# A change to a kernel

A Trainium2 kernel in raw Bass. Each change is traced through the code before it is run; then its result is given, and at the end why.

## The inputs

From the reference program:

~~~python
D_MODEL = 1024
BATCH = 1
SEQ = 256
DEPTH = 2
CHUNK = 64
Q_BLOCK = 128
HEAD_DIM = 64
ROPE_DIM = HEAD_DIM // 4
ROPE_THETA = 500000.0
RMS_EPS = 1e-6
A_HEADS = D_MODEL // (2 * HEAD_DIM)
A_WIDTH = A_HEADS * HEAD_DIM
B_HEADS = D_MODEL // (4 * HEAD_DIM)
B_QK_WIDTH = B_HEADS * 2 * HEAD_DIM
B_VDIM = 2 * HEAD_DIM
B_WIDTH = B_HEADS * B_VDIM
C_WIDTH = D_MODEL // 2
CONV_W = 3
D_HEADS = D_MODEL // (2 * HEAD_DIM)
D_WIDTH = D_HEADS * HEAD_DIM
D_LEFT_CHUNKS = 8
D_BAND = (D_LEFT_CHUNKS + 1) * CHUNK
REL_CLIP = 128
X_HEADS = 4
X_HEAD_DIM = D_MODEL // X_HEADS
N_MEM = 256
D_FF = 2816
N_EVEN = (DEPTH + 1) // 2
N_ODD = DEPTH // 2
EVEN_SIZES = (A_WIDTH, A_WIDTH, A_WIDTH, A_HEADS, B_QK_WIDTH, B_QK_WIDTH, B_WIDTH)
ODD_SIZES = (C_WIDTH, C_WIDTH, C_WIDTH, D_WIDTH, D_WIDTH, D_WIDTH)
EVEN_IN = 3 * A_WIDTH + A_HEADS + 2 * B_QK_WIDTH + B_WIDTH
ODD_IN = 3 * C_WIDTH + 3 * D_WIDTH
EVEN_MIX = A_WIDTH + B_WIDTH
ODD_MIX = C_WIDTH + D_WIDTH
RET_HEADS = 4
def setup_inputs(seed=0):
    out = dict(first_inputs(seed))
    for name, value in second_inputs(seed + 1).items():
        if name != "x":
            out[name + "_2"] = value
    return out
def setup_inputs(seed=0):
    import zlib
    import numpy as np
    out = dict(_drawn_inputs(seed))
    spreads = {}
    factors = {'odd_qk_gains': 8.0,
     'x_qk_gains': 4.244,
     'gla_b_a_2': 17.194,
     'ffn_post_norm_2': 2.785,
     'ffn_pre_norm_2': 3.062,
     'gla_w_a2_2': 2.703,
     'mix_norm_2': 2.764}
    for name, (base, spread) in spreads.items():
        noise = np.random.default_rng([zlib.crc32(name.encode()), seed]).standard_normal(out[name].shape)
        drawn = base * np.exp(spread * noise) if base else spread * noise
        out[name] = jnp.asarray(drawn.astype(out[name].dtype))
    for name, factor in factors.items():
        out[name] = (out[name] * factor).astype(out[name].dtype)
    return out
~~~

## The kernel

This version passes the check below. Parts that the changes do not touch are left out, as marked.

~~~python
from collections import namedtuple
from contextlib import ExitStack
import numpy as np
import concourse.bass as bass
from concourse import mybir
F32 = mybir.dt.float32
F32R = mybir.dt.float32r
I32 = mybir.dt.int32
ALU = mybir.AluOpType
ACT = mybir.ActivationFunctionType
AX = mybir.AxisListType
P = 128
T = 256
D = 1024
KB = D // P
# ... lines 16 to 21 stand in the diff
GATE, UP, OTHER = range(3)
RING = 4
BANKS = 4
class Stages:
    pass
class Progress:
# ... lines 28 to 34 stand in the diff
        self.gen = 0
        self.fill = 0
        self.head = 0
        self.rot = 0
        self.att = 0
# ... lines 40 to 50 left out
    for name, width in ([(f"ln{l}{j}", 8) for l in range(2) for j in range(5)]
                        + [("pre0", 8), ("pre1", 8), ("mix0", 8), ("mix1", 8), ("post0", 8), ("post1", 8), ("final", 8)]
                        + [("even", 4), ("odd", 2), ("subln", 1), ("x0", 4), ("x1", 4), ("conv", 12),
                           ("ba", 4), ("fb", 1)]):
# ... lines 55 to 57 left out
def plan_stream(io):
    loads, units, outs, lin = [], [], [], {}
    slot, holder = 0, [None] * RING
    def add(name, chunks, rows, mode, src, need, frees=lambda c: OTHER, width=CW, row0=0):
        nonlocal slot
        u0, o0, halves = len(units), len(outs), width // P
        for c, (w, col) in enumerate(chunks):
            if mode == "T" and slot % 2:
                slot = (slot + 1) % RING
            for k0 in range(row0, rows, 8):
                nk = min(8, rows - k0)
                loads.append((w[k0 * P:(k0 + nk) * P, col:col + width].rearrange("(k p) n -> p k n", p=P), nk, width))
                for half in range(halves):
                    out = o0 + halves * c + half
                    first, last = k0 == row0, k0 + nk == rows
                    if last:
                        outs.append((len(units), frees(c)))
                    i = len(units)
                    units.append(Unit(len(loads) - 1, half, k0, nk, first, last, out, mode, src,
                                      need if src != "hid" else HB * need + k0 + nk, slot, holder[slot],
                                      i + 2 if mode == "T" and half == 0 else i + 1))
                    holder[slot] = units[-1].held
                    slot = (slot + 1) % RING
        lin[name] = Linear(u0, len(units), o0, len(outs))
    def cols(w, c0, n):
        return [(w, c0 + c) for c in range(0, n, CW)]
    gen, fill = 0, 0
# ... lines 85 to 89 left out
    def project(w, *parts):
        for name, c0, width in parts:
            add(name, cols(w, c0, width), KB, "T" if name in VALUES else "F", "hn", gen)
    for n in range(2):
        def fused(w):
            return [x for c in range(0, FF, CW) for x in ((w, c), (w, FF + c))]
        kv = io["x_w_kv"][n]
# ... lines 97 to 104 stand in the diff
            w, wo = io["odd_w_in"][0], io["odd_w_out"][0]
            project(w, ("dq", 1536, 512), ("dk", 2048, 512), ("dv", 2560, 512))
            add("memk1", cols(kv, 0, D), KB, "F", "mn", fill)
            project(w, ("cb", 0, 512), ("cc", 512, 512), ("ch", 1024, 512))
        add(f"memv{n}", cols(kv, D, D), KB, "T", "mn", fill)
        gen, fill = gen + 1, fill + 1
# ... lines 111 to 138 left out
def build(nc, io, out):
# ... lines 140 to 142 left out
    for _, kind in outs:
# ... lines 144 to 151 left out
    with ExitStack() as ctx:
        def sb(name, shape, dt=F32):
            return ctx.enter_context(nc.sbuf_tensor(name, shape, dt))
        def sem(name):
            return ctx.enter_context(nc.semaphore(name))
# ... lines 157 to 168 left out
        keep = sb("keep", [P, 16, T])
        prob = sb("prob", [P, 3, 2, T])
        probT = sb("probT", [P, 2, 2, T])
# ... lines 172 to 175 left out
        hidf = sb("hidf", [P, 2, T])
# ... lines 177 to 182 left out
        work = sb("work", [P, 2 * HB, T])
        ident, ones, ones64, perm_rope, perm_ret = (mats[:, i, :] for i in range(5))
        reverse = mats[:, 6, :]
# ... lines 186 to 188 left out
        wide = ctx.enter_context(nc.psum_tensor("wide", [P, 4, 512], F32))
# ... lines 190 to 194 left out
        silu_done, hid_mul, hid_hi_ready, hid_lo_ready = sem("silu_done"), sem("hid_mul"), sem("hid_hi_ready"), sem("hid_lo_ready")
        squares_added = sem("squares_added")
        squares, sums_done, std_done, normed = sem("squares"), sem("sums_done"), sem("std_done"), sem("normed")
        const_in, mats_in, mem_in, x_in = sem("const_in"), sem("mats_in"), sem("mem_in"), sem("x_in")
        dve_chain, act_chain, pool_chain = sem("dve_chain"), sem("act_chain"), sem("pool_chain")
        head_sq, head_sums, head_std, head_normed = sem("head_sq"), sem("head_sums"), sem("head_std"), sem("head_normed")
        rot_done, rot_added = sem("rot_done"), sem("rot_added")
        scores, biased, expd, probs, turned, turned_copied = (
            sem("scores"), sem("biased"), sem("expd"), sem("probs"), sem("turned"), sem("turned_copied"))
        attended, att_out = sem("attended"), sem("att_out")
# ... lines 205 to 210 stand in the diff
        ret_s, ret_p, ret_o, ret_copied = sem("ret_s"), sem("ret_p"), sem("ret_o"), sem("ret_copied")
        gla_mm, gla_dve, gla_act = sem("gla_mm"), sem("gla_dve"), sem("gla_act")
        mean_off, mean_sums, mean_act, mean_normed = sem("mean_off"), sem("mean_sums"), sem("mean_act"), sem("mean_normed")
        final_out = sem("final_out")
        inverted = sem("inverted")
        keys_sq, keys_added, keys_scaled, keys_sums, keys_std = (
            sem("keys_sq"), sem("keys_added"), sem("keys_scaled"), sem("keys_sums"), sem("keys_std"))
        query_sq, query_sums, query_std = sem("query_sq"), sem("query_sums"), sem("query_std")
        band_in, band_turned, band_masked = sem("band_in"), sem("band_turned"), sem("band_masked")
# ... lines 220 to 222 left out
        def vals(a, nb):
            return work[:, a:a + nb, :].rearrange("p b t -> p (b t)").rearrange("p (i n) -> p i n", i=2)
        dest = {"aq": 16, "ak": 20, "bq": 24, "bk": 28, "av": 32, "bv": 36,
                "dq": 16, "dk": 20, "cb": 24, "cc": 28, "ch": 32, "dv": 36,
                "rq": 16, "rk": 20, "rg": 24, "eq": 28, "ek": 32, "rv": 36, "ev": 40,
# ... lines 228 to 257 stand in the diff
                return [i for name in names for i in range(lin[name].u0, lin[name].u1)]
            def project(*names):
                s.project(span(*names))
# ... lines 261 to 266 left out
            def head(src, nb, per, gain, before=(), after=()):
                s.head_norm(c, src, nb, per, gain, before, after)
                c.head += 1
            def spread(ids, steps=11):
# ... lines 271 to 273 left out
                    lists.append(ids[taken:upto])
                    taken = upto
# ... lines 276 to 282 stand in the diff
            def mean(nb, per, gate, before=()):
                s.mean_norm(c, nb, per, gate, before)
# ... lines 285 to 294 left out
            for n in range(2):
# ... lines 296 to 299 left out
                residual(f"down{2 * n}", 0.5, f"ln{n}1")
# ... lines 301 to 308 stand in the diff
                    head(work[:, 24:32, :], 8, 64, [("even", 2)] * 4 + [("even", 3)] * 4, bv[0:2], bv[2:4] + memv[0:2])
                    rotate(work[:, 24:32, :], perm_rope, rope_c, rope_s, memv[2:4])
                    att("B", [memv[4:6], memv[6:8], [(0, 4)], half[0:1], half[1:2], half[2:3], half[3:4], [], [], [], []])
# ... lines 312 to 387 left out
        nmax = small[:, 16:22].rearrange("p (s q) -> p s q", s=3)
        rsum = small[:, 22:28].rearrange("p (s q) -> p s q", s=3)
        rinv = small[:, 28:34].rearrange("p (s q) -> p s q", s=3)
        rinv_lam = small[:, 34:36]
        key_sq, key_sum, key_rstd = work[:, 24:32, :], work[:, 32:36, :], work[:, 36:40, :]
# ... lines 393 to 400 stand in the diff
        block = ctx.enter_context(nc.Block())
        @block.sync
        def _(sp):
            sp.dma_start(gains[:, :], io["gains"]).then_inc(const_in, 16)
            sp.dma_start(x[:, :, :], io["x"].rearrange("(k p) t -> p k t", p=P)).then_inc(x_in, 16)
            for r, (src, nk, width) in enumerate(loads):
                if r == 1:
                    sp.dma_start(mats[:, :, :], io["mats"]).then_inc(mats_in, 16)
                    sp.dma_start(colc[:, :], io["cols"]).then_inc(mats_in, 16)
# ... lines 410 to 417 left out
        def _(pe):
# ... lines 419 to 483 left out
            def write_out(gain):
# ... lines 485 to 487 left out
            def ffn_up(f, n, c, gain):
                l = lin[f"up{f}"]
                for j, i in enumerate(range(l.u0, l.u1)):
                    unit(i)
                    if n is not None and j == 11:
                        pe.wait_ge(squares_added, 7 * (c.norm + 1))
# ... lines 494 to 499 stand in the diff
                    mm = nc.tensor.matmul(wide[:, b, :], m, t1[:, 2 * b:2 * b + 2, :].rearrange("p b t -> p (b t)"),
# ... lines 501 to 503 left out
            def rotate(c, src, perm, cs, sn, between):
                if c.rot == 0:
                    pe.wait_ge(head_normed, c.head)
                else:
                    pe.wait_ge(out_evac, state.evac)
                if c.mean:
                    pe.wait_ge(mean_act, 6 * c.mean)
                for n, b in enumerate((0, 2, 1, 3)):
                    pe_rot = nc.tensor.matmul(wide[:, n, :], perm, src[:, 2 * b:2 * b + 2, :].rearrange("p b t -> p (b t)"),
# ... lines 513 to 555 stand in the diff
                        pe.wait_ge(turned_copied, c.pv + n + 1)
                        if fresh and group:
# ... lines 558 to 566 stand in the diff
                    take(between[i])
            def cross_attend(c, n, xq, xo):
# ... lines 569 to 633 left out
                turn(3)
# ... lines 635 to 647 stand in the diff
                pe.wait_ge(out_evac, state.evac)
                v, taken = vals(36, 4), 0
                for h in range(5):
                    if h < 4:
                        if h < 2:
# ... lines 653 to 669 stand in the diff
                    taken = upto
            def mean_norm(c, nb, per, gate, before):
                for step in range(2):
# ... lines 673 to 678 left out
                    src = cat if step == 0 else t1
# ... lines 680 to 706 left out
            def gla_outputs(between):
# ... lines 708 to 710 left out
                for n in range(3):
                    for h in range(4):
                        if n:
                            pe.wait_ge(gla_dve, 5 + 4 * (n - 1) + h + 1)
                        p0 = 64 * (n % 2)
# ... lines 716 to 720 left out
                for b in range(8):
# ... lines 722 to 732 left out
                    if b == 3:
# ... lines 734 to 741 stand in the diff
            order(s)
        @block.scalar
        def _(act):
            s = Stages()
            state = Progress()
            def link(ins):
                state.chain += 1
                ins.then_inc(act_chain, 1)
                act.wait_ge(act_chain, state.chain)
# ... lines 751 to 767 left out
            def logs():
                nc.scalar.preload_act_table_set("natural_log_exp_and_others")
# ... lines 770 to 853 left out
            def head_norm(c, src, nb, per, gain, before, after):
                act.wait_ge(out_evac, state.evac)
                act.wait_ge(gate_step, 4)
                if c.group:
                    act.wait_ge(att_out, c.group)
                if c.head:
                    act.wait_ge(head_normed, c.head)
                nc.scalar.activation(t1[:, 0:nb, :], src, ACT.Square).then_inc(head_sq, 1)
                take(before)
                logs()
                act.wait_ge(head_sums, c.head + 1)
# ... lines 865 to 890 stand in the diff
                    if i - 2 in pv_of:
                        n = pv_of[i - 2]
# ... lines 893 to 900 stand in the diff
                        cat_split_blocks(pvs[pv_of[i - 3]][2])
                    take(between[i])
            def cross_keys(c, n):
                nc.scalar.activation(key_sq, memk_out, ACT.Square).then_inc(keys_sq, 1)
            def cross_attend(c, n, xq, xo):
# ... lines 906 to 963 left out
                copy_turned(3)
# ... lines 965 to 972 stand in the diff
                nc.scalar.activation(forget_z(2), forget_z(2), ACT.Ln, bias=1.0).then_inc(gate_step, 1)
            def mean_norm(c, nb, per, gate, before):
# ... lines 975 to 980 left out
                act.wait_ge(out_evac, state.evac)
                nc.scalar.activation(gate, gate, ACT.Silu).then_inc(mean_act, 1)
# ... lines 983 to 1014 left out
            s.setup, s.rms, s.residual, s.ffn_up, s.project, s.first_fill = setup, rms, residual, ffn_up, take, first_fill
            s.cat_split, s.head_norm, s.attend, s.forget_gates = cat_split, head_norm, attend, forget_gates
# ... lines 1017 to 1023 stand in the diff
            s = Stages()
            state = Progress()
            def link(ins):
                state.chain += 1
                ins.then_inc(dve_chain, 1)
                dve.wait_ge(dve_chain, state.chain)
# ... lines 1030 to 1179 left out
            def head_norm(c, src, nb, per, gain, before, after):
# ... lines 1181 to 1184 left out
                for b in range(nb):
                    ins = nc.vector.scalar_tensor_tensor(src[:, b, :], src[:, b, :], gain_col(gain[b]), t2[:, b, :],
# ... lines 1187 to 1189 left out
            def rotate(c, src, perm, cs, sn, between):
                if c.rot == 0:
                    dve.wait_ge(head_normed, c.head)
                else:
                    dve.wait_ge(tables_in, 16 * 3)
                    dve.wait_ge(out_evac, state.evac)
                for n, b in enumerate((0, 2, 1, 3)):
                    pair, turned_pair = src[:, 2 * b:2 * b + 2, :], t1[:, 2 * b:2 * b + 2, :]
                    dve.wait_ge(rot_done, c.rot + n + 1)
                    nc.vector.tensor_tensor(turned_pair, wide[:, n, :].rearrange("p (a t) -> p a t", a=2),
                                            sn.to_broadcast([P, 2, T]), ALU.mult)
# ... lines 1201 to 1218 stand in the diff
                        dve.wait_ge(scores, g + 1)
                        if i - 3 in pv_of:
# ... lines 1221 to 1246 stand in the diff
                        dve.wait_ge(attended, c.pv + n + 1)
                        nc.vector.tensor_copy(cat[:, b[0]:b[-1] + 1, :],
# ... lines 1249 to 1252 left out
            def cross_keys(c, n):
# ... lines 1254 to 1257 left out
                for e in range(2):
                    ins = nc.vector.tensor_scalar(k[:, :, e, :], k[:, :, e, :], x_gain[:, 2 * n + e:2 * n + e + 1], None, ALU.mult)
                ins.then_inc(keys_scaled, 1)
            def cross_attend(c, n, xq, xo):
                def bias(h):
# ... lines 1263 to 1310 left out
            def forget_gates(c):
                dve.wait_ge(out_evac, state.evac)
                z, a, e, f = (forget_z(i) for i in range(4))
# ... lines 1314 to 1332 stand in the diff
                dve.wait_ge(out_evac, state.evac)
                for b in range(4):
                    link(nc.vector.tensor_tensor(ch[:, b, :], cc[:, b, :], ch[:, b, :], ALU.mult))
# ... lines 1336 to 1342 left out
            def retention(between):
                taken = 0
                for h in range(5):
                    if h < 4:
# ... lines 1347 to 1354 stand in the diff
                    upto = next_of(between, taken, h, 5)
# ... lines 1356 to 1414 left out
            def gla_outputs(between):
                for n in range(3):
                    for h in range(4):
                        dve.wait_ge(gla_mm, 4 + 4 * n + h)
                        if n == 0:
                            ins = nc.vector.tensor_copy(g_state[:, 0, h, :], wide[:, h, 0:T])
                        else:
                            dve.wait_ge(gla_dve, 5 + 4 * (n - 1) + h + 1)
                            ins = nc.vector.scalar_tensor_tensor(g_state[:, n, h, :], g_state[:, n - 1, h, :],
                                                                 g_decay[:, 4 * h + n:4 * h + n + 1], wide[:, h, 0:T],
                                                                 ALU.mult, ALU.add)
                        ins.then_inc(gla_dve, 1)
# ... lines 1427 to 1432 left out
            s.setup, s.rms, s.residual, s.ffn_up, s.project, s.first_fill = setup, rms, residual, ffn_up, take, first_fill
# ... lines 1434 to 1440 stand in the diff
        def _(pool):
            s = Stages()
            def add_squares(i):
                for k in range(1, 8):
# ... lines 1445 to 1447 left out
                    nc.gpsimd.tensor_tensor(t1[:, 0, :], t1[:, 0, :], t1[:, k, :], ALU.add).then_inc(squares_added, 1)
            def setup():
# ... lines 1450 to 1457 stand in the diff
            def first_fill(gain):
                add_squares(0)
            def ffn_up(f, n, c, gain):
                if f == 1:
                    pool.wait_ge(mn_lo_ready, 8 * c.fill)
                    pool.dma_start(keep[:, 0:8, :], io["mem"].rearrange("(k p) t -> p k t", p=P)).then_inc(mem_in, 16)
                if n is not None:
                    add_squares(c.norm)
            def residual(c, name, scale, gain):
# ... lines 1467 to 1473 stand in the diff
                        pool.dma_start(band(h), skew).then_inc(band_in, 16)
# ... lines 1475 to 1481 stand in the diff
                pool.wait_ge(pool_chain, 2)
                nc.gpsimd.memset(carry.rearrange("p h t -> p (h t)").rearrange("p (c j) -> p c j", j=64)[:, :, 0:1], 0.0)\
# ... lines 1484 to 1490 stand in the diff
PI = float(np.float32(np.pi))
TWO_PI = 2.0 * float(np.pi)
TWO_PI_PARTS = (6.28125, 1014 * 2.0 ** -19, TWO_PI - 6.28125 - 1014 * 2.0 ** -19)
ROUND = 1.5 * 2.0 ** 23
def constants():
# ... lines 1496 to 1517 left out
    off = f32(-1e30)
# ... lines 1519 to 1530 stand in the diff
    rot = np.stack([np.cos(ret), np.sin(ret), np.cos(dil), np.sin(dil)], axis=1).astype(f32)
    return {"mats": mats, "cols": cols, "masks": np.ascontiguousarray(masks), "decay": decay, "rotations": rot}
# ... lines 1533 to 1540 left out
        return np.concatenate([v, v], axis=-1).T
# ... lines 1542 to 1556 left out
    band = np.concatenate([np.repeat(rel[:, 0:1], 127, axis=1), rel, np.repeat(rel[:, 256:257], 128, axis=1)], axis=1)
# ... lines 1558 to 1571 left out
    io = {k[3:]: nc.dram_tensor(k, a.shape, mybir.dt.from_np(a.dtype), kind="ExternalInput").ap() for k, a in arrays.items()}
# ... lines 1573 to 1576 left out
~~~

## The check

Each version is built for the chip and then run in the instruction-level simulator with its race detector on. The run must end, and the outputs must be finite and agree with the reference within bounds. A version can fail by a data race, a semaphore race, a deadlock, NaN or inf, wrong values, a read of memory that it has not written, or a refusal by the build. The simulator fills memory that was never written with NaN and refuses most reads of bytes that still belong to an earlier tile. The race detector takes semaphore waits and drains, with what follows from them, as order. Queue order serves between TensorE's matmuls and transposes, except in the row-tile case below; on another engine it does not order a compute instruction's write after an earlier compute instruction's read, whatever the distance. It also counts as data races, when nothing orders them, two engines on one PSUM bank and 32-partition quadrant, reads included; two matmuls from different row tiles of one tiling mode into one bank and quadrant; and two Pool instructions in which different Q7 cores both read or both write the same 16 partitions, the cores being counted from each operand's start partition. A wait on an engine's compute instruction covers its earlier compute instructions. Most reads of SBUF or PSUM bytes last written under another tensor's name are refused, padding included.

## Change 1, to the kernel above

~~~diff
--- before.py
+++ after.py
@@ -16,6 +16,7 @@
 FF = 2816
 HB = FF // P
 CW = 256
+TRI = 3 * P
 EPS = 1e-6
 MEM_NORMS = 2
 LAMBDA_INIT = 0.8 - 0.6 * float(np.exp(-0.0))
@@ -28,7 +29,6 @@
     def __init__(self):
         self.split = self.evac = self.chain = 0
         self.sums = self.at = None
-        self.scaled = 0
 class Counts:
     def __init__(self):
         self.norm = 0
@@ -97,8 +97,8 @@
         ffn(2 * n, fused(io["ffn1_w_in"][n]), io["ffn1_w_out"][n])
         if n == 0:
             w, wo = io["even_w_in"][0], io["even_w_out"][0]
+            add("af", [(w, 1536)], KB, "F", "hn", gen, width=P)
             project(w, ("aq", 0, 512), ("ak", 512, 512), ("av", 1024, 512))
-            add("af", [(w, 1536)], KB, "F", "hn", gen, width=P)
             add("memk0", cols(kv, 0, D), KB, "F", "mn", fill)
             project(w, ("bq", 1544, 512), ("bk", 2056, 512), ("bv", 2568, 512))
         else:
@@ -205,6 +205,7 @@
         masks_in, pos_in, lam_in, wa_in, tables_in = (
             sem("masks_in"), sem("pos_in"), sem("lam_in"), sem("wa_in"), sem("tables_in"))
         gate_step = sem("gate_step")
+        gates_spread, gates_masked, gates_plain = sem("gates_spread"), sem("gates_masked"), sem("gates_plain")
         rope_step = sem("rope_step")
         lam_step = sem("lam_step")
         conv_done = sem("conv_done")
@@ -228,30 +229,41 @@
                 "gq": 16, "gk": 20, "gr": 24, "gv": 32,
                 "memk0": 0, "memk1": 0, "memv0": 8, "memv1": 8, "xq0": 16, "xq1": 16}
         nblk = {n: (lin[n].o1 - lin[n].o0) for n in dest}
-        causal, chunked = keep[:, 8:10, :], keep[:, 10:12, :]
+        def flat(a):
+            return a.rearrange("p q t -> p (q t)")
+        def lower(a):
+            return flat(a)[:, 0:TRI]
+        triangle, chunked = keep[:, 8, 0:P], lower(keep[:, 10:12, :])
         rope_c, rope_s = keep[:, 12:13, :], keep[:, 13:14, :]
-        dil_bias = work[:, 4:6, :]
-        chunked_odd = work[:, 40:42, :]
+        dil_bias, chunked_odd = lower(work[:, 4:6, :]), lower(work[:, 40:42, :])
         ret_c, ret_sn = work[:, 0:1, :], work[:, 1:2, :]
         dil_c, dil_sn = work[:, 2:3, :], work[:, 3:4, :]
-        decay = keep[:, 8:16, :].rearrange("p (h k) t -> p h k t", h=4)
+        decay = keep[:, 8:16, :].rearrange("p (h k) t -> p h (k t)", h=4)[:, :, 0:TRI]
         def band(h):
             return work[:, 8 + 2 * h:10 + 2 * h, :] if h < 4 else keep[:, 8 + 2 * (h - 4):10 + 2 * (h - 4), :]
-        cum, ncum = keep[0:8, 14, :], keep[0:8, 15, :]
+        ncum = keep[0:8, 15, :]
+        def gate_bias(h):
+            if h < 5:
+                return flat(work[:, 8:16, :])[:, TRI * h:TRI * h + TRI]
+            return flat(keep[:, 4:8, :])[:, TRI * (h - 5):TRI * (h - 4)] if h < 7 else lower(hidf)
+        def slot_prob(g):
+            return lower(prob[:, g % 3, :, :])
+        def slot_turned(n):
+            return lower(probT[:, n % 2, :, :])
         def half(a, h):
             return work[64 * (h % 2):64 * (h % 2) + 64, a + h // 2, :]
         def attention(kind):
             def halves(v, b0):
                 return [(h, [(v[:, :, 64 * h:64 * h + 64], 0, 64 * (h % 2))], [b0 + h // 2] if h % 2 else []) for h in range(8)]
             if kind == "A":
-                return ([([half(16, h)], [half(20, h)], causal, h, None) for h in range(8)], halves(vals(32, 4), 0), 0.125)
+                return ([(half(16, h), half(20, h), gate_bias(h), None) for h in range(8)], halves(vals(32, 4), 0), 0.125)
             if kind == "B":
                 v = vals(36, 4)
-                return ([([half(24, i)], [half(28, i)], chunked, None, i - 1 if i % 2 else None) for i in range(8)],
+                return ([(half(24, i), half(28, i), chunked, i - 1 if i % 2 else None) for i in range(8)],
                         [(2 * h + 1, [(v[:, :, P * h:P * h + P], 0, 0)], [4 + h]) for h in range(4)], 0.125)
             if kind == "D":
-                return ([([half(16, h)], [half(20, h)], band(h), None, None) for h in range(8)], halves(vals(36, 4), 4), 0.125)
-            return ([([half(28, h)], [half(32, h)], dil_bias, None, None) for h in range(8)], halves(vals(40, 4), 4), 0.125)
+                return ([(half(16, h), half(20, h), lower(band(h)), None) for h in range(8)], halves(vals(36, 4), 4), 0.125)
+            return ([(half(28, h), half(32, h), dil_bias, None) for h in range(8)], halves(vals(40, 4), 4), 0.125)
         def order(s):
             c = Counts()
             def span(*names):
@@ -276,7 +288,7 @@
                 return lists
             def att(kind, between, final=False):
                 items, pvs, scale = attention(kind)
-                s.attend(c, items, pvs, scale, between, final)
+                s.attend(c, kind, items, pvs, scale, between, final)
                 c.att += len(items)
                 c.pv += len(pvs)
                 c.group += sum(1 for _, _, out in pvs if out)
@@ -301,8 +313,13 @@
                 rms("x")
                 memk = span(f"memk{n}")
                 if n == 0:
-                    project("aq", "ak", "av", "af")
+                    project("af")
                     s.forget_gates(c)
+                    project("aq")
+                    s.forget_sums(c)
+                    project("ak")
+                    s.gate_biases(c)
+                    project("av")
                     head(work[:, 16:24, :], 8, 64, ["even"] * 4 + [("even", 1)] * 4, memk[0:2], memk[2:5])
                     att("A", spread(memk[5:8] + span("bq", "bk")))
                     bv, memv, half = span("bv"), span("memv0"), span("mixout0a")
@@ -393,8 +410,6 @@
         query_rstd = small[:, 50:58].rearrange("p (h q) -> p h q", h=4)
         x_gain = small[:, 58:62]
         lam_sum, lam_exp, neg_lam = small[:, 40:42], small[:, 42:44], small[:, 44:45]
-        def scale_by_act(items):
-            return items[0][2] is chunked or items[0][2] is dil_bias
         fills = {"hn": (hn_hi, hn_lo, hn_hi_ready, hn_lo_ready), "mn": (mn_hi, mn_lo, mn_hi_ready, mn_lo_ready)}
         def forget_z(i):
             return t2[0:8, 2 + i, :]
@@ -494,6 +509,7 @@
                         nc.tensor.matmul(wide[:, 1, 0:T], ones, t1[:, 0, :], start=True, stop=True).then_inc(sums_done, 1)
             def head_norm(c, src, nb, per, gain, before, after):
                 take(before)
+                pe.wait_ge(gates_masked, 8)
                 pe.wait_ge(head_sq, c.head + 1)
                 m = ones64 if per == 64 else ones
                 for b in range(nb // 2):
@@ -513,43 +529,32 @@
                                               start=True, stop=True)
                     pe_rot.then_inc(rot_done, 1)
                 take(between)
-            def attend(c, items, pvs, scale, between, final):
+            def attend(c, kind, items, pvs, scale, between, final):
                 pv_of = {it: n for n, (it, _, _) in enumerate(pvs)}
                 pe.wait_ge(head_std, c.head)
                 pe.wait_ge(head_normed, c.head)
-                rotated = scale_by_act(items)
+                rotated = kind in "BE"
                 if c.mean:
                     pe.wait_ge(mean_act, 6 * c.mean)
-                if items[0][3] is not None:
-                    pe.wait_ge(gate_step, 4)
                 group, fresh = c.group, True
                 for i in range(len(items) + 3):
                     if i < len(items):
-                        q, k, bias, gate, _ = items[i]
+                        q, k, _, _ = items[i]
                         if rotated and i in (0, 2):
                             pe.wait_ge(rot_added, c.rot - 2 + i)
                         if i >= 2:
                             pe.wait_ge(biased, c.att + i - 1)
-                        for t in range(2):
-                            o = wide[:, i % 2, T * t:T * t + T]
-                            for e in range(len(q)):
-                                mm = nc.tensor.matmul(o, q[e][:, P * t:P * t + P], k[e],
-                                                      start=e == 0, stop=e == len(q) - 1 and gate is None)
-                            if gate is not None:
-                                row = ident[0:8, gate:gate + 1]
-                                nc.tensor.matmul(o, cum[:, P * t:P * t + P], row.to_broadcast([8, T]), start=False, stop=False)
-                                mm = nc.tensor.matmul(o, row.to_broadcast([8, P]), ncum, start=False, stop=True)
+                        nc.tensor.matmul(wide[:, i % 2, 0:P], q[:, 0:P], k[:, 0:P], start=True, stop=True)
+                        mm = nc.tensor.matmul(wide[:, i % 2, P:TRI], q[:, P:T], k, start=True, stop=True)
                         mm.then_inc(scores, 1)
                     if i - 2 in pv_of:
                         n = pv_of[i - 2]
                         pe.wait_ge(probs, c.att + i - 1)
                         if c.pv + n:
                             pe.wait_ge(turned_copied, c.pv + n)
-                        p = prob[:, (c.att + i - 2) % 3]
-                        for kt in range(2):
-                            for qt in range(2):
-                                mm = nc.tensor.transpose(wide[:, 2, T * kt + P * qt:T * kt + P * qt + P],
-                                                         p[:, qt, P * kt:P * kt + P], ident)
+                        p = slot_prob(c.att + i - 2)
+                        for b in range(3):
+                            mm = nc.tensor.transpose(wide[:, 2, P * b:P * b + P], p[:, P * b:P * b + P], ident)
                         mm.then_inc(turned, 1)
                     if i - 3 in pv_of:
                         n = pv_of[i - 3]
@@ -558,9 +563,9 @@
                             pe.wait_ge(att_out, group)
                         for v, e, p0 in pvs[n][1]:
                             m = v.shape[2]
-                            for kt in range(2):
-                                mm = nc.tensor.matmul(wide[p0:p0 + m, 3, T * e:T * e + T], v[:, kt, :], probT[:, n % 2, kt, :],
-                                                      start=kt == 0, stop=kt == 1)
+                            o = wide[p0:p0 + m, 3, T * e:T * e + T]
+                            nc.tensor.matmul(o, v[:, 0, :], slot_turned(n)[:, 0:T], start=True, stop=False)
+                            mm = nc.tensor.matmul(o[:, P:T], v[:, 1, :], slot_turned(n)[:, T:TRI], start=False, stop=True)
                         mm.then_inc(attended, 1)
                         fresh = bool(pvs[n][2])
                         group += fresh
@@ -635,13 +640,20 @@
                 take(xo[3:4])
                 weigh(3)
                 take(xo[4:8])
+            def gate_biases(c):
+                pe.wait_ge(gate_step, 4)
+                for h in range(8):
+                    mm = nc.tensor.matmul(wide[:, h // 2, T * (h % 2):T * (h % 2) + T], ident[0:8, h:h + 1].to_broadcast([8, P]),
+                                          ncum, start=True, stop=True)
+                    if h % 2:
+                        mm.then_inc(gates_spread, 1)
             def band_bias(c):
                 pe.wait_ge(band_in, 16 * 9)
                 pe.wait_ge(head_std, c.head)
                 for h in range(8):
                     if h >= 4:
                         pe.wait_ge(band_masked, h - 3)
-                    nc.tensor.matmul(wide[:, h % 4, :], reverse, band(h).rearrange("p q k -> p (q k)"), start=True, stop=True)\
+                    nc.tensor.matmul(wide[:, h % 4, 0:TRI], reverse, lower(band(h)), start=True, stop=True)\
                         .then_inc(band_turned, 1)
                 pe.wait_ge(band_masked, 8)
             def retention(between):
@@ -653,17 +665,18 @@
                             pe.wait_ge(rot_added, 6 + 2 * h)
                         if h >= 2:
                             pe.wait_ge(ret_p, h - 1)
-                        for kt in range(2):
-                            mm = nc.tensor.matmul(wide[:, h % 2, T * kt:T * kt + T], work[:, 20 + h, P * kt:P * kt + P],
-                                                  work[:, 16 + h, :], start=True, stop=True)
+                        nc.tensor.matmul(wide[:, h % 2, 0:T], work[:, 20 + h, 0:P], work[:, 16 + h, :], start=True, stop=True)
+                        mm = nc.tensor.matmul(wide[:, h % 2, T:TRI], work[:, 20 + h, P:T], work[:, 16 + h, P:T],
+                                              start=True, stop=True)
                         mm.then_inc(ret_s, 1)
                     if h:
                         pe.wait_ge(ret_p, h)
                         if h >= 3:
                             pe.wait_ge(ret_copied, h - 2)
-                        for kt in range(2):
-                            mm = nc.tensor.matmul(wide[:, 2 + h % 2, 0:T], v[:, kt, P * (h - 1):P * h], probT[:, (h - 1) % 2, kt, :],
-                                                  start=kt == 0, stop=kt == 1)
+                        p = slot_turned(h - 1)
+                        nc.tensor.matmul(wide[:, 2 + h % 2, 0:T], v[:, 0, P * (h - 1):P * h], p[:, 0:T], start=True, stop=False)
+                        mm = nc.tensor.matmul(wide[:, 2 + h % 2, P:T], v[:, 1, P * (h - 1):P * h], p[:, T:TRI],
+                                              start=False, stop=True)
                         mm.then_inc(ret_o, 1)
                     upto = next_of(between, taken, h, 5)
                     take(between[taken:upto])
@@ -734,8 +747,8 @@
                         take(between[3:4])
             s.setup, s.rms, s.residual, s.ffn_up, s.project, s.write_out = setup, rms, residual, ffn_up, take, write_out
             s.band_bias, s.conv = band_bias, take
-            s.first_fill = s.cat_split = s.forget_gates = s.cross_keys = lambda *a: None
-            s.cross_attend = cross_attend
+            s.first_fill = s.cat_split = s.forget_gates = s.forget_sums = s.cross_keys = lambda *a: None
+            s.cross_attend, s.gate_biases = cross_attend, gate_biases
             s.head_norm, s.rotate, s.attend = head_norm, rotate, attend
             s.retention, s.mean_norm = retention, mean_norm
             s.gla_gates, s.gla_scores, s.gla_outputs = gla_gates, gla_scores, gla_outputs
@@ -865,26 +878,17 @@
                 o, i = t2[:, 0:nb, :].rearrange("p (b a) t -> p b (a t)", a=2), wide[:, 0:nb // 2, :]
                 rsqrt(o, 1.0 / per, i, o).then_inc(head_std, 1)
                 take(after)
-            def attend(c, items, pvs, scale, between, final):
+            def attend(c, kind, items, pvs, scale, between, final):
                 pv_of, group = {it: n for n, (it, _, _) in enumerate(pvs)}, c.group
-                by_act = scale_by_act(items)
                 state.at = c
                 if final:
                     act.wait_ge(unit_done, last_reader["mn", c.fill - 1] + 1)
                 for i in range(len(items) + 3):
-                    if by_act and 1 <= i <= len(items) and items[i - 1][4] is None:
-                        g = c.att + i - 1
-                        state.scaled += 1
-                        act.wait_ge(inverted, state.scaled)
-                        for qt in range(2):
-                            p = prob[:, g % 3, qt, :]
-                            e = nc.scalar.activation(p, p, ACT.Copy, scale=rinv[:, g % 3, qt:qt + 1])
-                        e.then_inc(probs, 1)
                     if i < len(items):
                         g = c.att + i
                         act.wait_ge(biased, g + 1)
                         for qt in range(2):
-                            p = prob[:, g % 3, qt, :]
+                            p = slot_prob(g)[:, P * qt:TRI if qt else P]
                             e = nc.scalar.activation(p, p, ACT.Exp, bias=nmax[:, g % 3, qt:qt + 1],
                                                      accum_out=rsum[:, g % 3, qt:qt + 1])
                         e.then_inc(expd, 1)
@@ -893,8 +897,7 @@
                         act.wait_ge(turned, c.pv + n + 1)
                         if n >= 2:
                             act.wait_ge(attended, c.pv + n - 1)
-                        nc.scalar.activation(probT[:, n % 2, :, :], wide[:, 2, :].rearrange("p (k q) -> p k q", k=2),
-                                             ACT.Copy).then_inc(turned_copied, 1)
+                        nc.scalar.activation(slot_turned(n), wide[:, 2, 0:TRI], ACT.Copy).then_inc(turned_copied, 1)
                     if final and i - 3 in pv_of and pvs[pv_of[i - 3]][2]:
                         group += 1
                         act.wait_ge(att_out, group)
@@ -965,8 +968,12 @@
                 take(xo[3:4])
                 high_out(3)
                 take(xo[4:8])
+            def gate_biases(c):
+                for h in range(8):
+                    act.wait_ge(gates_spread, h // 2 + 1)
+                    nc.scalar.activation(gate_bias(h)[:, P:2 * P], wide[:, h // 2, T * (h % 2):T * (h % 2) + P], ACT.Copy)\
+                        .then_inc(gates_plain, 1)
             def forget_gates(c):
-                logs()
                 act.wait_ge(gate_step, 1)
                 nc.scalar.activation(forget_z(2), forget_z(1), ACT.Exp, scale=-1.0).then_inc(gate_step, 1)
                 act.wait_ge(gate_step, 2)
@@ -1017,7 +1024,8 @@
             s.cross_keys, s.cross_attend = cross_keys, cross_attend
             s.mean_norm, s.gla_gates, s.gla_scores, s.rotate = mean_norm, gla_gates, gla_scores, rotate
             s.retention = s.conv = s.gla_outputs = take
-            s.band_bias = s.write_out = lambda *a: None
+            s.band_bias = s.write_out = s.forget_sums = lambda *a: None
+            s.gate_biases = gate_biases
             order(s)
         @block.vector
         def _(dve):
@@ -1201,18 +1209,16 @@
                     link(nc.vector.tensor_tensor(pair, pair, cs.to_broadcast([P, 2, T]), ALU.mult))
                     nc.vector.tensor_tensor(pair, pair, turned_pair, ALU.add).then_inc(rot_added, 1)
                 take(between)
-            def attend(c, items, pvs, scale, between, final):
+            def attend(c, kind, items, pvs, scale, between, final):
                 pv_of = {it: n for n, (it, _, _) in enumerate(pvs)}
-                by_act = scale_by_act(items)
                 state.at = c
                 dve.wait_ge(masks_in, 32)
-                if c.head == 4:
+                if kind == "A":
+                    dve.wait_ge(gates_plain, 8)
+                    dve.wait_ge(gates_masked, 8)
+                if kind == "D":
                     dve.wait_ge(band_masked, 8)
                 for i in range(len(items) + 3):
-                    if by_act and 1 <= i <= len(items) and items[i - 1][4] is None:
-                        g = c.att + i - 1
-                        dve.wait_ge(expd, g + 1)
-                        nc.vector.reciprocal(rinv[:, g % 3, :], rsum[:, g % 3, :]).then_inc(inverted, 1)
                     if i < len(items):
                         g = c.att + i
                         bias = items[i][2]
@@ -1221,26 +1227,29 @@
                             dve.wait_ge(turned, c.pv + pv_of[i - 3] + 1)
                         if i >= 2:
                             dve.wait_ge(probs, g - 1)
-                        src = wide[:, i % 2, :].rearrange("p (q k) -> p q k", q=2)
-                        link(nc.vector.scalar_tensor_tensor(prob[:, g % 3, :, :], src, scale, bias, ALU.mult, ALU.add))
-                        nc.vector.tensor_reduce(nmax[:, g % 3, :], prob[:, g % 3, :, :], AX.X, ALU.max, negate=True)\
+                        p = slot_prob(g)
+                        link(nc.vector.scalar_tensor_tensor(p, wide[:, i % 2, 0:TRI], scale, bias, ALU.mult, ALU.add))
+                        nc.vector.tensor_reduce(nmax[:, g % 3, 0:1], p[:, 0:P], AX.X, ALU.max, negate=True)
+                        nc.vector.tensor_reduce(nmax[:, g % 3, 1:2], p[:, P:TRI], AX.X, ALU.max, negate=True)\
                             .then_inc(biased, 1)
-                    if 1 <= i <= len(items) and not (by_act and items[i - 1][4] is None):
+                    if 1 <= i <= len(items):
                         g = c.att + i - 1
-                        partner = items[i - 1][4]
+                        partner = items[i - 1][3]
                         dve.wait_ge(expd, g + 1)
                         link(nc.vector.reciprocal(rinv[:, g % 3, :], rsum[:, g % 3, :]))
-                        p = prob[:, g % 3, :, :]
+                        p = slot_prob(g)
                         if partner is None:
-                            nc.vector.tensor_tensor(p, p, rinv[:, g % 3, :].unsqueeze(2).to_broadcast([P, 2, T]), ALU.mult)\
+                            nc.vector.tensor_scalar(p[:, 0:P], p[:, 0:P], rinv[:, g % 3, 0:1], None, ALU.mult)
+                            nc.vector.tensor_scalar(p[:, P:TRI], p[:, P:TRI], rinv[:, g % 3, 1:2], None, ALU.mult)\
                                 .then_inc(probs, 1)
                         else:
                             link(nc.vector.tensor_scalar(rinv_lam, rinv[:, g % 3, :], neg_lam, None, ALU.mult))
                             dve.wait_ge(probs, g)
-                            for qt in range(2):
-                                ins = nc.vector.scalar_tensor_tensor(p[:, qt, :], p[:, qt, :], rinv_lam[:, qt:qt + 1],
-                                                                     prob[:, (g - 1) % 3, qt, :], ALU.mult, ALU.add)
-                            ins.then_inc(probs, 1)
+                            first = slot_prob(g - 1)
+                            nc.vector.scalar_tensor_tensor(p[:, 0:P], p[:, 0:P], rinv_lam[:, 0:1], first[:, 0:P],
+                                                           ALU.mult, ALU.add)
+                            nc.vector.scalar_tensor_tensor(p[:, P:TRI], p[:, P:TRI], rinv_lam[:, 1:2], first[:, P:TRI],
+                                                           ALU.mult, ALU.add).then_inc(probs, 1)
                     if i - 3 in pv_of and pvs[pv_of[i - 3]][2]:
                         n = pv_of[i - 3]
                         b = pvs[n][2]
@@ -1314,19 +1323,27 @@
                 link(nc.vector.tensor_scalar(z, z, gain_col("fb")[0:8], None, ALU.add))
                 link(nc.vector.tensor_scalar(a, z, -1.0, None, ALU.mult))
                 nc.vector.tensor_tensor(a, a, z, ALU.max).then_inc(gate_step, 1)
+            def forget_sums(c):
+                z, a, e, f = (forget_z(i) for i in range(4))
                 dve.wait_ge(gate_step, 3)
                 link(nc.vector.scalar_tensor_tensor(f, z, 0.0, e, ALU.min, ALU.subtract))
                 link(nc.vector.memset(a, 1.0))
                 link(nc.vector.tensor_tensor_scan(z, a, f, 0.0, ALU.mult, ALU.add))
-                nc.vector.tensor_scalar(cum, z, 8.0, None, ALU.mult)
-                nc.vector.tensor_scalar(ncum, z, -8.0, None, ALU.mult).then_inc(gate_step, 1)
+                nc.vector.tensor_scalar(ncum, z, -1.0, None, ALU.mult).then_inc(gate_step, 1)
+            def gate_biases(c):
+                dve.wait_ge(masks_in, 32)
+                for h in range(8):
+                    dve.wait_ge(gates_plain, h // 2 * 2 + 2)
+                    nc.vector.tensor_tensor(gate_bias(h).rearrange("p (b k) -> p b k", b=3)[:, 0::2, :],
+                                            wide[:, h // 2, T * (h % 2):T * (h % 2) + T].rearrange("p (b k) -> p b k", b=2),
+                                            triangle.unsqueeze(1).to_broadcast([P, 2, P]), ALU.add).then_inc(gates_masked, 1)
             def band_bias(c):
                 for h in range(8):
                     dve.wait_ge(band_turned, h + 1)
-                    for qt in range(2):
-                        ins = nc.vector.tensor_tensor(band(h)[:, qt, :], wide[:, h % 4, T * (1 - qt):T * (1 - qt) + T],
-                                                      chunked_odd[:, qt, :], ALU.add)
-                    ins.then_inc(band_masked, 1)
+                    bias = lower(band(h))
+                    nc.vector.tensor_tensor(bias[:, 0:P], wide[:, h % 4, T:TRI], chunked_odd[:, 0:P], ALU.add)
+                    nc.vector.tensor_tensor(bias[:, P:TRI], wide[:, h % 4, 0:T], chunked_odd[:, P:TRI], ALU.add)\
+                        .then_inc(band_masked, 1)
             def conv(ids):
                 cb, cc, ch, y = work[:, 24:28, :], work[:, 28:32, :], work[:, 32:36, :], t1[:, 0:4, :]
                 w = gains[:, GC["conv"]:GC["conv"] + 12]
@@ -1347,8 +1364,8 @@
                         dve.wait_ge(ret_s, h + 1)
                         if h >= 2:
                             dve.wait_ge(ret_o, h - 1)
-                        nc.vector.tensor_tensor(probT[:, h % 2, :, :], wide[:, h % 2, :].rearrange("p (k q) -> p k q", k=2),
-                                                decay[:, h, :, :], ALU.mult).then_inc(ret_p, 1)
+                        nc.vector.tensor_tensor(slot_turned(h), wide[:, h % 2, 0:TRI], decay[:, h, :], ALU.mult)\
+                            .then_inc(ret_p, 1)
                     if h:
                         dve.wait_ge(ret_o, h)
                         nc.vector.tensor_copy(cat[:, h - 1, :], wide[:, 2 + h % 2, 0:T]).then_inc(ret_copied, 1)
@@ -1434,7 +1451,7 @@
             s.cat_split, s.head_norm, s.attend, s.forget_gates, s.write_out = cat_split, head_norm, attend, forget_gates, write_out
             s.rotate, s.conv, s.retention, s.mean_norm = rotate, conv, retention, mean_norm
             s.gla_gates, s.gla_scores, s.gla_outputs = gla_gates, gla_scores, gla_outputs
-            s.band_bias = band_bias
+            s.band_bias, s.forget_sums, s.gate_biases = band_bias, forget_sums, gate_biases
             s.cross_keys, s.cross_attend = cross_keys, cross_attend
             order(s)
         @block.gpsimd
@@ -1450,8 +1467,8 @@
                 pool.dma_start(prob[:, 0, 0, :], io["lam"].partition_broadcast(P)).then_inc(lam_in, 16)
                 pool.dma_start(pos[:, :], io["positions"].partition_broadcast(P)).then_inc(pos_in, 16)
                 pool.dma_start(keep[:, 0:8, :], io["mem"].rearrange("(k p) t -> p k t", p=P)).then_inc(mem_in, 16)
-                pool.dma_start(causal, io["masks"][:, 0:2, :]).then_inc(masks_in, 16)
-                pool.dma_start(chunked, io["masks"][:, 2:4, :]).then_inc(masks_in, 16)
+                pool.dma_start(keep[:, 8:10, :], io["masks"][:, 0:2, :]).then_inc(masks_in, 16)
+                pool.dma_start(keep[:, 10:12, :], io["masks"][:, 2:4, :]).then_inc(masks_in, 16)
                 nc.gpsimd.memset(wa2[96:128, :], 0.0).then_inc(pool_chain, 1)
                 pool.wait_ge(pool_chain, 1)
                 pool.dma_start(wa2[112:128, :], io["wa2"]).then_inc(wa_in, 16)
@@ -1467,7 +1484,7 @@
                 add_squares(c.norm)
                 if name == "down2":
                     pool.wait_ge(unit_done, lin[name].u1)
-                    pool.dma_start(chunked_odd, io["masks"][:, 2:4, :]).then_inc(band_in, 16)
+                    pool.dma_start(work[:, 40:42, :], io["masks"][:, 2:4, :]).then_inc(band_in, 16)
                     for h in range(8):
                         b = io["band"]
                         skew = bass.AP(b.tensor, 512 * h, [[1, P], [P, 2], [1, T]])
@@ -1475,7 +1492,7 @@
                 if name == "down4":
                     pool.wait_ge(unit_done, lin[name].u1)
                     pool.dma_start(work[:, 0:4, :], io["rotations"]).then_inc(tables_in, 16)
-                    pool.dma_start(dil_bias, io["masks"][:, 4:6, :]).then_inc(tables_in, 16)
+                    pool.dma_start(work[:, 4:6, :], io["masks"][:, 4:6, :]).then_inc(tables_in, 16)
                     pool.dma_start(keep[:, 8:16, :], io["decay"]).then_inc(tables_in, 16)
             def gla_gates(between):
                 nc.gpsimd.memset(carry, 1.0).then_inc(pool_chain, 1)
@@ -1484,7 +1501,7 @@
                     .then_inc(pool_chain, 1)
                 nc.gpsimd.memset(g_scores, 0.0).then_inc(pool_chain, 1)
             s.setup, s.first_fill, s.ffn_up, s.residual, s.gla_gates = setup, first_fill, ffn_up, residual, gla_gates
-            s.cross_keys = s.cross_attend = lambda *a: None
+            s.cross_keys = s.cross_attend = s.forget_sums = s.gate_biases = lambda *a: None
             s.rms = s.project = s.head_norm = s.attend = s.mean_norm = s.cat_split = s.rotate = lambda *a: None
             s.forget_gates = s.band_bias = s.conv = s.retention = s.gla_scores = s.gla_outputs = s.write_out = lambda *a: None
             order(s)
@@ -1519,12 +1536,15 @@
     count = ((q >= k) & (q - k <= 128)) * 1.0 + ((q >= k) & ((q - k) % 4 == 0)) + ((q >= k) & ((q - k) % 16 == 0))
     kinds = [np.where(q >= k, f32(0), off), np.where(q // 64 >= k // 64, f32(0), off),
              np.where(count > 0, np.log(np.maximum(count, 1.0)), off)]
-    masks = np.concatenate([m.astype(f32).reshape(2, P, T).transpose(1, 0, 2) for m in kinds], axis=1)
+    masks = np.zeros((P, 6, T), f32)
+    for i, m in enumerate(kinds):
+        masks[:, 2 * i:2 * i + 2].reshape(P, 2 * T)[:, 0:TRI] = np.concatenate([m[0:P, 0:P], m[P:T, 0:P], m[P:T, P:T]], axis=1)
     decay = np.zeros((P, 8, T), f32)
     for h in range(4):
         g = 1.0 - 2.0 ** (-5.0 - h)
         d = np.where(k >= q, g ** np.maximum(k - q, 0), 0.0) * P ** -0.5
-        decay[:, 2 * h:2 * h + 2] = d.reshape(2, P, T).transpose(1, 0, 2)
+        decay[:, 2 * h] = d[0:P]
+        decay[:, 2 * h + 1, 0:P] = d[P:T, P:T]
     freq = f32(10000.0) ** (-np.linspace(0.0, 1.0, 64, dtype=f32))
     ret = t.astype(f32)[None, :] * freq[p % 64][:, None]
     dil = t.astype(f32)[None, :] * cols[:, 1:2]
~~~

### Trace

1. Hunks in order.
- `TRI = 384`; `scaled` leaves `Progress`.
- `af` moves ahead of `aq` in the weight stream.
- Three semaphores: `gates_spread`, `gates_masked`, `gates_plain`.
- Views: `lower` (first 384 of 512 flat columns), `triangle`, `gate_bias(h)` over `work[8:16]`, `keep[4:8]`, `hidf`; `slot_prob`, `slot_turned`; items become 4-tuples; `cum` goes.
- `order`: af, forget_gates, aq, forget_sums, ak, gate_biases, av.
- PE: `head_norm` waits `gates_masked` 8; attend, band and retention go triangular; new `gate_biases` uses all four banks of `wide`.
- ACT: the scaling branch and one `logs()` go; two-piece Exp; triangular copy; `gate_biases`.
- DVE: triangular attend, split forget work, `gate_biases`, band, retention.
- Pool: DMA destinations spelled out. Host: masks and decay repacked.

2. Stream order. `plan_stream` now adds af, aq, ak, av, memk0, and `order` projects af, aq, ak, av, then memk. They agree. af is one unit, aq and ak four each, so `av` starts at another slot parity; `if mode == "T" and slot % 2: slot = (slot + 1) % RING` realigns it. Stream order holds.

3. Does the block layout agree everywhere? Scores: `wide[:, i%2, 0:P]` is (q0,k0) and `[P:TRI]` is q1 against all k, so blocks are q0k0, q1k0, q1k1. Masks concatenate `m[0:P,0:P], m[P:T,0:P], m[P:T,P:T]`, the same. The host assignment through `.reshape(P, 2*T)` needs a view: the last two dimensions of the slice are contiguous, so they merge without a copy and the write lands in `masks`. The omitted block q<128, k>=128 is masked in the causal, chunked and dilated kinds alike.

4. Transposes of b=0,1,2 give k0q0, k0q1, k1q1. PV multiplies v0 by `[0:T]` with start, then v1 by `[T:TRI]` into `o[:, P:T]` with start=False. The first matmul set the bits on all T columns, so the second adds; columns 0:P rightly get v0 only. The Trainium skill's PSUM page says flag-less writes add where the bit is set, element by element. A head with p0=0 and one with p0=64 are in different quadrants, so one start does not clear the other. `stop` falls on a sub-range; that skill says last_mm has no effect.

5. Row tiles: `half(16, h)` starts at partition 64*(h%2) and the bank is i%2. Items 0, 2 use tile 0 in bank 0; items 1, 3 tile 64 in bank 1; B and E alike. No two row tiles meet in a bank.

6. Gate bias value. Lhs is a broadcast column h of `ident[0:8]`, rhs `ncum`, so every row of the half bank is -cum_k. Formerly 8(cum_q - cum_k) times 0.125; cum_q is constant along a softmax row and drops out. `ncum` now carries -1.0, and bias is added after `scale`. ACT puts the k0 half in block 1 (unmasked, correct for q1k0); DVE puts k0 and k1 in blocks `0::2` plus `triangle`, taken from mask columns 0:128. All 384 columns are written. Sizes: 5*384=1920 of 2048 in work, 768 of 1024 in keep, 384 of 512 in hidf.

7. Gate bias banks. PE increments `gates_spread` after each odd h, so a bank is full. ACT for h waits h//2+1. DVE for h=0 waits `gates_plain` 2, h=3 waits 4, h=7 waits 8: both ACT reads of that bank are over, hence no ACT/DVE collision. PE next writes `wide` in `head_norm`, after `gates_masked` 8. Before: earlier ACT reads of rms sums precede ACT's Ln (step 3), which DVE awaits before step 4, which PE awaits. DVE reads one PSUM and one SBUF input, which is legal.

8. Are the reused bytes free? `work[8:16]` held FFN hidden halves: PE's down matmuls precede the spread matmuls that ACT waits on. `keep[4:8]` held mem for the norm; ACT's first write follows gate_step 4 from DVE and so DVE's earlier reads, and DVE's write follows `gates_plain`, so ACT's. `hidf` likewise. Afterwards memv0 goes to 8:16, projected only from head B: ACT's Exp waited `biased`, and DVE's bias read has a `link`. Pool's reload of `keep[0:8]` at f==1 waits only `mn_lo_ready 8*c.fill`, possibly long met. However, Pool must first pass `add_squares` of the residuals after the mixers; its wait lies in lines left out, but those squares come after attention by need. Closed as far as printed.

9. Gate steps: DVE 1, ACT 2 and 3, DVE 4 in `forget_sums`. `memset(a)` comes after step 3, so ACT's read of it is done. PE issues ak before waiting for 4, while DVE needs only aq's evacuations first; ACT's gate work precedes its aq. There is no cycle. `head_norm` on ACT keeps `gate_step, 4` before overwriting t2. Dropping `logs()` leaves table selection to what rms left; the Trainium skill says a back-end pass puts a load before activations that need one.

10. Attend pipeline on DVE. At i=0: stt, link, two reduces, second increments `biased`. At i=1: item 1 biased, then item 0: wait expd, reciprocal linked, two scalings, `probs` 1. At i=2: wait probs g-1 = 1, already given. Slot reuse at i=3: `turned` for item 0 is awaited where it is in pv_of; in B item 0 is read by item 1's stt, covered by probs 2. `rinv_lam` rewritten at item 3 follows probs of item 1. At the end, `attended` covers the last transposes. ACT no longer increments `probs`, so it has one producer in attend. Exp pieces are `0:P` and `P:TRI`, each with its own nmax and rsum column.

11. Did the removed names have other users? `inverted`, `state.scaled`, `scale_by_act`, `causal`, `cum` are gone or idle in printed lines; cross_attend is largely left out, so nothing more can be said.

12. Band: a=1 first half sits at `wide[T:TRI]` and serves q0k0; a=0 at `[0:T]` serves q1, as `T*(1-qt)` did. Decay: even block k0 by all q, odd block `d[P:T,P:T]`; retention writes key tile 0 to 0:T and tile 1 for late q to T:TRI. Both agree.

13. Weighing: no fault was met. The riskiest new access is gate bias storage in `keep[4:8]` and `work[8:16]`, closed by `pe.wait_ge(gate_step, 4)` with `act.wait_ge(gates_spread, h // 2 + 1)`. The remaining doubt is in unseen users of removed names and the builder's view of the partial stop. The forecast is a pass.

Verdict before the run: it passes the check (chance of passing: 83 in 100).

### Result

The version passed the check. It also gave the right result on a Trainium2 chip.

## Why change 1 passed

A near version failed with a data race:

~~~text
PsumBankConflict: PSUM bank conflict (core 0): Activation READ(wide) and the earlier PE WRITE(wide) both use PSUM bank 4, partitions 0-31, and nothing orders them: the earlier instruction is PE instruction #1807 and engine Activation is only synchronized with PE instructions through #1806.
Prior Instruction I-2941 :  PE Matmult out=[dt.float32@wide_set+256:[[2048, 128], [1, 256]]] in=[dt.float32@keep_set+3840:[[4096, 8], [1, 256]], dt.float32@mats_set+1:[[896, 8], [0, 128]]] start_tensor_calc=True stop_tensor_calc=True tile_size=(32, 128) tile_position=(0, 0)  update:S[gates_spread]++1
[cut]
~~~

From that version to this one:

~~~diff
--- before.py
+++ after.py
@@ -644,6 +644,8 @@
                 pe.wait_ge(gate_step, 4)
                 for h in range(8):
-                    nc.tensor.matmul(wide[:, h // 2, T * (h % 2):T * (h % 2) + T], ident[0:8, h:h + 1].to_broadcast([8, P]), ncum,
-                                     start=True, stop=True).then_inc(gates_spread, 1)
+                    mm = nc.tensor.matmul(wide[:, h // 2, T * (h % 2):T * (h % 2) + T], ident[0:8, h:h + 1].to_broadcast([8, P]),
+                                          ncum, start=True, stop=True)
+                    if h % 2:
+                        mm.then_inc(gates_spread, 1)
             def band_bias(c):
                 pe.wait_ge(band_in, 16 * 9)
@@ -969,5 +971,5 @@
             def gate_biases(c):
                 for h in range(8):
-                    act.wait_ge(gates_spread, h + 1)
+                    act.wait_ge(gates_spread, h // 2 + 1)
                     nc.scalar.activation(gate_bias(h)[:, P:2 * P], wide[:, h // 2, T * (h % 2):T * (h % 2) + P], ACT.Copy)\
                         .then_inc(gates_plain, 1)
@@ -1332,5 +1334,5 @@
                 dve.wait_ge(masks_in, 32)
                 for h in range(8):
-                    dve.wait_ge(gates_spread, h + 1)
+                    dve.wait_ge(gates_plain, h // 2 * 2 + 2)
                     nc.vector.tensor_tensor(gate_bias(h).rearrange("p (b k) -> p b k", b=3)[:, 0::2, :],
                                             wide[:, h // 2, T * (h % 2):T * (h % 2) + T].rearrange("p (b k) -> p b k", b=2),
~~~

The easiest place to break is `gate_biases`, where two heads share each bank of `wide`: head h fills columns `T * (h % 2)` onward of bank `h // 2`. TensorE writes both halves, ScalarE copies one block of each, VectorE then reads each whole half.

The near version incremented `gates_spread` after every matmul and let ScalarE go on at `h + 1`. ScalarE could then read head 0's half while PE instruction #1807 (`wide_set+256`, the odd head's half of the same bank) was still unordered: the message says Activation was synchronized only through #1806. The columns differ, but the PSUM page's rule is per bank and 32-partition quadrant, reads included, so disjoint columns do not help.

Here `if h % 2: mm.then_inc(gates_spread, 1)` counts finished banks, and `act.wait_ge(gates_spread, h // 2 + 1)` admits ScalarE only after both matmuls of the bank. VectorE's wait in the near version was also on `gates_spread`, at `h + 1`, which for an even head left the bank's odd matmul unordered as for ScalarE, and did not order VectorE against ScalarE's reads; `dve.wait_ge(gates_plain, h // 2 * 2 + 2)` waits for both copies of the bank: 2 for heads 0 and 1, 8 for heads 6 and 7. VectorE's pairs are not named in the message; conflicts there are likely, but no run shown reports them.

The trace in hindsight. The forecast was right. Step 7 decided it: it found the bank-wise count, gave 2 for h=0, 4 for h=3 and 8 for h=7, and these recount correctly. Step 13 names the storage in `keep` and `work` as the riskiest access, though it cites the deciding `gates_spread` wait beside it. Step 8 rested partly on left-out lines for Pool's `add_squares`, and step 11 could not see all of cross attention; the pass settles both for the simulator. Step 9 left table loading to the builder, and the chip run gave right results without the extra `logs()`.

To carry over. When several matmuls fill one PSUM bank and other engines read parts of it, check that the first reader waits for the bank's last write and a second engine waits for the first reader's last read; disjoint columns do not separate engines.
